# A change to a kernel

A Trainium2 kernel in raw Bass. Each change is traced through the code before it is run; then its result is given, and at the end why.

## The inputs

From the reference program:

~~~python
D_MODEL = 1024
BATCH = 1
SEQ = 1024
DEPTH = 1
CHUNK = 64
QUERY_BLOCK = 128
FOX_HEAD_DIM = 64
N_FOX_HEADS = (D_MODEL // 2) // FOX_HEAD_DIM
D_FOX = N_FOX_HEADS * FOX_HEAD_DIM
GDN_HEAD_DIM = 128
N_GDN_HEADS = (D_MODEL // 2) // GDN_HEAD_DIM
D_GDN = N_GDN_HEADS * GDN_HEAD_DIM
D_MIX = D_FOX + D_GDN
CONV_K = 4
D_FF = 4 * D_MODEL
EPS = 1e-6
PROJ_SIZES = (D_FOX, D_FOX, D_FOX, N_FOX_HEADS, D_GDN, D_GDN, D_GDN, N_GDN_HEADS, N_GDN_HEADS, D_GDN)
D_PROJ = sum(PROJ_SIZES)
kernel_name = "fox_gdn_hymba_sandwich_block"
_drawn_inputs = setup_inputs
def setup_inputs(seed: int = 0) -> dict:
    key = jax.random.key(seed)
    ks = jax.random.split(key, 16)
    f32 = jnp.float32
    def gain(k, n):
        return 1.0 + 0.1 * jax.random.normal(k, (n,), f32)
    x = jax.random.normal(ks[0], (BATCH, SEQ, D_MODEL), f32)
    pre_mix_norm = gain(ks[1], D_MODEL)
    w_in = jax.random.normal(ks[2], (D_MODEL, D_PROJ), f32) * D_MODEL ** -0.5
    fox_f_bias = 3.0 + 0.5 * jax.random.normal(ks[3], (N_FOX_HEADS,), f32)
    fox_out_norm = gain(ks[4], FOX_HEAD_DIM)
    gdn_conv_w = jax.random.normal(ks[5], (CONV_K, 3 * D_GDN), f32) * CONV_K ** -0.5
    gdn_a_log = jnp.log(jax.random.uniform(ks[6], (N_GDN_HEADS,), f32, 1.0, 16.0))
    dt = jnp.exp(jax.random.uniform(ks[7], (N_GDN_HEADS,), f32, np.log(1e-3), np.log(1e-1)))
    gdn_dt_bias = dt + jnp.log(-jnp.expm1(-dt))
    gdn_out_norm = gain(ks[8], GDN_HEAD_DIM)
    w_out = jax.random.normal(ks[9], (D_MIX, D_MODEL), f32) * D_MIX ** -0.5
    post_mix_norm = gain(ks[10], D_MODEL)
    pre_mlp_norm = gain(ks[11], D_MODEL)
    w_up = jax.random.normal(ks[12], (D_MODEL, D_FF), f32) * D_MODEL ** -0.5
    w_down = jax.random.normal(ks[13], (D_FF, D_MODEL), f32) * D_FF ** -0.5
    post_mlp_norm = gain(ks[14], D_MODEL)
    return {"x": x, "pre_mix_norm": pre_mix_norm, "w_in": w_in, "fox_f_bias": fox_f_bias,
            "fox_out_norm": fox_out_norm, "gdn_conv_w": gdn_conv_w, "gdn_a_log": gdn_a_log,
            "gdn_dt_bias": gdn_dt_bias, "gdn_out_norm": gdn_out_norm, "w_out": w_out,
            "post_mix_norm": post_mix_norm, "pre_mlp_norm": pre_mlp_norm, "w_up": w_up,
            "w_down": w_down, "post_mlp_norm": post_mlp_norm}
def setup_inputs(seed=0):
    import zlib
    import numpy as np
    out = dict(_drawn_inputs(seed))
    spreads = {}
    factors = {}
    for name, (base, spread) in spreads.items():
        noise = np.random.default_rng([zlib.crc32(name.encode()), seed]).standard_normal(out[name].shape)
        drawn = base * np.exp(spread * noise) if base else spread * noise
        out[name] = __import__('jax').numpy.asarray(drawn.astype(out[name].dtype))
    for name, factor in factors.items():
        out[name] = (out[name] * factor).astype(out[name].dtype)
    return out
~~~

## The kernel

This version passes the check below. Parts that the changes do not touch are left out, as marked.

~~~python
from contextlib import ExitStack
import itertools
import concourse.bass as bass
from concourse import mybir
F32 = mybir.dt.float32
F32R = mybir.dt.float32r
BF16 = mybir.dt.bfloat16
ALU = mybir.AluOpType
ACT = mybir.ActivationFunctionType
AX_X = mybir.AxisListType.X
P = 128
SEQ = 1024
D = 1024
KT = D // P
NT = SEQ // P
# ... lines 16 to 18 left out
CHUNK = 128
NCHUNK = SEQ // CHUNK
FOX_HEADS, FOX_DIM = 8, 64
GDN_HEADS, GDN_DIM = 4, 128
# ... lines 23 to 40 left out
PAIR_KINDS = [("FV", 0), ("GZ", 0), ("GQ", 0), ("FQ", 0), ("GK", 0), ("FK", 0), ("GV", 0),
# ... lines 42 to 50 left out
HT = NT // 2
IDENT, DECAY_MASK, LEVEL_MASK = 0, 1, 2
N_CONST = 2 + LEVELS
def numbered(names):
    return {name: n + 1 for n, name in enumerate(names)}
# ... lines 56 to 70 left out
    return what in ACT_READS or (what == "XR" and lev < LEVELS - 1)
FOX_TILES = [(h, hh, qb) for h in range(GDN_HEADS) for hh in range(2) for qb in range(NT)]
NFT = len(FOX_TILES)
# ... lines 74 to 80 left out
def at(engine, time, *item):
    PLAN[engine].append((time, item))
# ... lines 83 to 91 left out
        h, what, g, lev = name
        at("pe", t, "fill", name)
        if what in ("k", "q"):
# ... lines 95 to 122 left out
def plan_scan(h):
    length = PHASE if h + 1 < GDN_HEADS else LAST_PHASE
    for c in range(NCHUNK):
        t = (h + 1) * PHASE + (c + 0.3) * length / NCHUNK
        last = h == GDN_HEADS - 1
# ... lines 128 to 139 left out
        if c % 4 == 3:
            tail = ("gdn", h, c // 4)
            at("dve", t + 4.0, "tail_mean", tail)
            at("pool", t + 4.1, "tail_power", tail)
            for k in range(4):
                at("dve", t + (6.0 + 0.4 * k if last else 8.0 + 2.0 * k), "tail_norm", "gdn", (h, c - 3 + k))
def fox_weight(i):
    return 1.6 + 0.27 * FOX_TILES[i][2]
def plan_fox():
    total, share = sum(fox_weight(i) for i in range(NFT)), 0.84
    starts, done = [], 0.0
    for i in range(NFT + 2):
        part = done / total
        starts.append(FOX_START + part / share * (GDN_HEADS * PHASE - FOX_START) if part < share
                      else GDN_HEADS * PHASE + (part - share) / (1 - share) * LAST_PHASE)
        done += fox_weight(i) if i < NFT else 2.5
    at("act", 0.0, "k_hi", 0)
    at("dve", 0.0, "k_lo", 0)
    for i in range(NFT):
        b, nxt, end = starts[i], starts[i + 1], starts[i + 2]
        nk = FOX_TILES[i][2] + 1
        n, qb = divmod(i, NT)
# ... lines 162 to 171 left out
        if qb >= 4:
            at("pe", u, "turn", i, 1)
            at("dve" if FOX_CHUNK[(i, 1)] % 2 else "act", u + 0.55, "copy", i, 1)
        at("pe", u + 0.01, "pv", i, 0)
        v = max(nxt + 0.92 * length, u + 1.7)
        if qb >= 4:
# ... lines 178 to 184 stand in the diff
        if qb == 2 and 1 <= n < 2 * GDN_HEADS - 1:
            at("sp", b, "load", "fox", n + 1)
        if qb % HT == HT - 1:
# ... lines 188 to 195 stand in the diff
plan_fox()
ORDER = {engine: [item for _, item in sorted(items, key=lambda x: x[0])] for engine, items in PLAN.items()}
def numbered_of(engine, *kinds):
    return numbered([item for item in ORDER[engine] if item[0] in kinds])
FILLS = [item[1] for item in ORDER["pe"] if item[0] == "fill"]
FILL = numbered(FILLS)
ACT_PREP = numbered_of("act", "square", "read", "gl", "decay")
DVE_PREP = numbered_of("dve", "mean", "scale", "kb", "read")
POOL_PREP = numbered_of("pool", "power", "decay", "kd", "qd")
TAILS = [item[1] for item in ORDER["pool"] if item[0] == "tail_power"]
TAIL = numbered(TAILS)
MEAN = numbered([item[1] for item in ORDER["dve"] if item[0] == "tail_mean"])
NORM_SUM = numbered_of("dve", "mean")
K_SCALE = numbered_of("dve", "scale")
# ... lines 210 to 229 stand in the diff
    return (6, 7, 5, 4, 3) if f < IN_PRE else (1, 6, 7, 5, 2, 4, 3)
IN_SPLIT_ORDER, IN_UP_ORDER = list(IN_BEFORE), list(IN_BEFORE)
for _f in range(NPAIR):
    IN_SPLIT_ORDER += [(_f, i) for i in in_turns(_f)]
    IN_UP_ORDER += [(_f, i) for i in ((1, 6, 5, 7, 2, 4, 3) if _f == NPAIR - 1 else in_turns(_f))]
IN_UP, IN_SPLIT = numbered(IN_UP_ORDER), numbered(IN_SPLIT_ORDER)
# ... lines 236 to 243 left out
def in_splits_after(f, i):
    if f + 1 == NPAIR:
        return ()
    count, target = IN_SPLIT[(0, 3)], 0
    for g in range(f + 1):
        for j in in_turns(g):
            count = max(count, target)
            target = IN_SPLIT[(g + 1, j)] if (g + 1, j) not in IN_BEFORE else 0
            if (g, j) == (f, i):
                return IN_SPLIT_ORDER[count:max(count, target)]
# ... lines 254 to 262 left out
def wide(ap, n):
    return ap.unsqueeze(2).to_broadcast([ap.shape[0], ap.shape[1], n])
def stacked(ap, n):
    return ap.unsqueeze(1).to_broadcast([ap.shape[0], n, ap.shape[1]])
def build(nc, x, pre_mix_norm, w_in, fox_f_bias, fox_out_norm, gdn_conv_w, gdn_a_log,
# ... lines 268 to 274 left out
    with ExitStack() as ctx:
        def sem(name):
            return ctx.enter_context(nc.semaphore(name))
        ps = ctx.enter_context(nc.psum_tensor("ps", [P, 8 * 512], F32))
        def banks(first, count=1):
            return ps[:, first * 512:(first + count) * 512]
        def placed(name, at, shape, dt=F32):
            return nc.alloc_sbuf_tensor_at(name, shape, dt, offset=at)
        HK = KT // 2
# ... lines 284 to 292 left out
        fox_norm_row = placed("fox_norm_row", 144320, [P, FOX_DIM])
# ... lines 294 to 325 left out
        i_bt_hi = {i: placed(f"i_bt_hi{i}", at, [P, HK, HALF], F32R) for i, at in I_BT_AT.items()}
        i_bt_lo = {i: placed(f"i_bt_lo{i}", at + 8192, [P, HK, HALF], F32R) for i, at in I_BT_AT.items()}
# ... lines 328 to 331 left out
        i_ring_hi = {r: placed(f"i_ring_hi_{r}", at, [P, HK, P], F32R) for r, at in I_RING_AT.items()}
        i_ring_lo = {r: placed(f"i_ring_lo_{r}", at + 2048, [P, HK, P], F32R) for r, at in I_RING_AT.items()}
# ... lines 334 to 343 left out
        v_tok = [placed(f"v_tok{s}", 32896 - 4096 * s, [P, NT, P]) for s in range(2)]
# ... lines 345 to 353 left out
        k_first = placed("k_first", 159680, [P, SEQ], F32R)
        k_split = [placed(f"k_split{s}", 110720 + 4096 * s, [P, SEQ], F32R) for s in range(2)]
        cum_row = [placed(f"cum_row{s}", at, [P, SEQ]) for s, at in enumerate((123008, 118912))]
        probs = [placed(f"probs{s}", 127104 + 4096 * s, [P, SEQ]) for s in range(2)]
        probs_t = [placed(f"probs_t{s}", 135296 + 2048 * s, [P, 4, P]) for s in range(2)]
        q_hi = [placed(f"q_hi{s}", 139392 + 512 * s, [P, P], F32R) for s in range(2)]
# ... lines 360 to 366 stand in the diff
        sums = placed("sums", 146944, [P, 2, 4])
        means = placed("means", 146880, [P, 2, 4])
        powers = placed("powers", 146912, [P, 2, 4])
        k_scale = placed("k_scale", 146976, [P, 2, 4])
        q_sums = placed("q_sums", 147008, [P, 4])
        q_eps = placed("q_eps", 147040, [P, 2, NT])
        row_min = placed("row_min", SMALL + 64, [P, 2])
        row_sum = placed("row_sum", SMALL + 128, [P, 2, NT])
        fox_ss = placed("fox_ss", SMALL + 192, [P, 2, NT])
        fox_rr = placed("fox_rr", SMALL + 256, [P, 2, NT])
        fox_ms = placed("fox_ms", SMALL + 320, [P, 2, NT])
# ... lines 378 to 394 left out
        r_inv = placed("r_inv", 221120, [P, 2, 4, P])
        xb = placed("xb", 225216, [P, 2, 4, P])
        gate_ps = banks(6, 2)
        turned_ps = banks(4)
        fills = [banks(1), banks(2), banks(3)]
        scan_ps, late_scan, fox_s = banks(0), banks(1), banks(4, 2)
# ... lines 401 to 407 stand in the diff
            return bank(f).rearrange("p (t d) -> p t d", t=4)
        def turned_gates(row):
            return turned_ps.rearrange("p (t r) -> p t r", r=P)[:, :, row:row + GDN_HEADS].rearrange("p t h -> p h t")
        def side(f, s):
            return (o_top if s == 0 else o_bot)[f % 2]
        def tokens(n):
# ... lines 414 to 420 left out
        def mixed_fox(half, h):
            return mixed_half[half][:, :, h * P:(h + 1) * P]
        def mixed_gdn(half, h):
            return mixed_half[half][:, :, D_FOX + h * P:D_FOX + (h + 1) * P]
# ... lines 425 to 493 left out
        q_ready = sem("q_ready")
        fox_scored = sem("fox_scored")
        fox_max = sem("fox_max")
        fox_exp = sem("fox_exp")
        fox_turned = sem("fox_turned")
# ... lines 499 to 505 stand in the diff
        scale_step = sem("scale_step")
        tail_mean = sem("tail_mean")
        tail_power = sem("tail_power")
        z_normed = sem("z_normed")
        mixed_ready = sem("mixed_ready")
# ... lines 511 to 519 left out
        I_BT = numbered([(5, 0), (3, 0), (5, 1), (3, 1), (6, 0), (7, 0), (6, 1), (7, 1), (4, 2)])
# ... lines 521 to 532 left out
        POST = numbered(POST_ORDER)
        def x_banks(t):
            return banks(6 if t % 2 == 0 else 2, 2)
        def i_bank(f, which):
            return banks(4 * (f % 2) + "abcd".index(which))
# ... lines 538 to 559 left out
        def wait_read(eng, name):
# ... lines 561 to 565 left out
            else:
                eng.wait_ge(dve_prep, DVE_PREP[("kb" if what == "k" else "read", name)])
        def lane_moves(p, what):
            return 16 * ((2 * NBLOCK + 2) * p + {"blocks": NBLOCK, "in": NBLOCK + 1, "out": NBLOCK + 2, "t_low": 2 * NBLOCK + 2}[what])
        def heads_over(eng):
            eng.wait_ge(mixed_ready, len(NORMS))
# ... lines 572 to 682 left out
        UP, SPLIT = numbered(UP_ORDER), numbered(SPLIT_ORDER)
# ... lines 684 to 692 left out
        def splits_after(f, i):
            if f + 1 == FP:
                return ()
            count, target = SPLIT[(0, 3)], 0
            for g in range(f + 1):
                for j in up_turns(g):
                    count = max(count, target)
# ... lines 700 to 739 left out
        NSTEP = len(PASSES) * FP
# ... lines 741 to 770 left out
        def _(sp):
# ... lines 772 to 843 left out
            def load_kk(n):
                h, hh = divmod(n, 2)
# ... lines 846 to 850 left out
            def load_q2(n):
                h, hh = divmod(n, 2)
# ... lines 853 to 1069 left out
        def _(act):
# ... lines 1071 to 1142 left out
            def post(f, s):
                kind, _ = PAIR_KINDS[f]
# ... lines 1145 to 1153 left out
                else:
                    nc.scalar.activation(tile, tile, ACT.Copy, scale=FOX_DIM ** -0.5).then_inc(post_done, 1)
            for t in range(NT):
# ... lines 1157 to 1159 left out
                nc.scalar.activation(x_sq[:, :], x_in[t % 6][:, :], ACT.Square, accum_out=x_ss[:, t:t + 1]).then_inc(x_square, 1)
# ... lines 1161 to 1164 left out
                if t == 5:
                    act.wait_ge(gate_w_loaded, 48)
                    nc.scalar.activation(gate_w_hi[:, :, :], gate_w[:, :, :], ACT.Copy).then_inc(gate_w_hi_ready, 1)
# ... lines 1168 to 1208 left out
            def gates_out(half):
                act.wait_ge(gate_turned, 2 + half)
                act.wait_ge(gates_copied, 2 * half + 2)
                for kind, row in ((G_EXP, ROW_G), (G_REST, ROW_REST)):
                    nc.scalar.activation(gates_all[:, kind, :, half * HT:(half + 1) * HT], turned_gates(row), ACT.Exp).then_inc(gates_exp, 1)
            def k_hi(n):
# ... lines 1215 to 1219 left out
                nc.scalar.activation(k_parts(n)[:, :], kk_raw[:, :], ACT.Copy).then_inc(k_hi_ready, 1)
            def g_last_out(p):
# ... lines 1222 to 1224 left out
                last = decay[:, :, :].rearrange("p t d -> p (t d)")[:, CHUNK - 1::CHUNK]
# ... lines 1226 to 1232 left out
            def square(name):
                p, what, g, _ = name
# ... lines 1235 to 1237 left out
                if what == "k":
                    if p >= 1:
                        act.wait_ge(pool_prep, POOL_PREP[("kd", (p - 1, "knT", g, 0))])
                    nc.scalar.activation(kn[:, g, :, :], bank4(FILL[name] - 1), ACT.Square).then_inc(act_prep, 1)
# ... lines 1242 to 1244 left out
                nc.scalar.activation(q_sq[:, :, :], bank4(FILL[name] - 1), ACT.Square).then_inc(act_prep, 1)
            def read(name):
                p, what, g, _ = name
# ... lines 1248 to 1254 left out
                dst = {"fv": v_tok[s][:, four, :], "z": z_tok[s][:, four, :], "knT": knT[g][:, :, :],
# ... lines 1256 to 1259 left out
                if what == "z" and g == 0 and p >= 2:
                    act.wait_ge(mixed_ready, NORM[("gdn", (p - 2, NT - 1))])
                if what == "fv" and g == 0 and p >= 2:
                    act.wait_ge(fox_pv, last_chunk(16 * (p - 1) - 1) + 1)
                nc.scalar.activation(dst, bank4(FILL[name] - 1), ACT.Copy).then_inc(act_prep, 1)
            def p_chunk(i, c):
# ... lines 1266 to 1270 left out
                nc.scalar.activation(probs_t[0][:, 0:nb, :], fox_t(n)[:, 0:nb * P].rearrange("p (t d) -> p t d", t=nb), ACT.Copy).then_inc(pt_act, 1)
            def queries(i):
                n, qb = i // NT, i % NT
                if qb == 0:
# ... lines 1275 to 1279 left out
                nc.scalar.activation(q_hi[i % 2][:, :], q2[n % 2][:, qb * P:(qb + 1) * P], ACT.Copy).then_inc(q_hi_ready, 1)
            def fox_exps(i):
                nk = (FOX_TILES[i][2] + 1) * P
                n, qb = divmod(i, NT)
                act.wait_ge(fox_max, i + 1)
                if n >= 2 and qb % HT == 0:
                    act.wait_ge(tail_mean, MEAN[("fox", n - 2, qb // HT)])
                nc.scalar.activation(probs[i % 2][:, 0:nk], probs[i % 2][:, 0:nk], ACT.Exp, bias=row_min[:, i % 2:i % 2 + 1], scale=-1.0,
# ... lines 1288 to 1303 stand in the diff
                    act.wait_ge(late_out, LATE_OUT[(h, c)])
                    src = late_scan[:, 0:P]
                else:
                    act.wait_ge(state_ready, h * NCHUNK + c + 1)
                    src = scan_ps[:, 2 * P:3 * P]
                nc.scalar.activation(mixed_gdn(c // HT, h)[:, c % HT, :], src, ACT.Copy).then_inc(o_read, 1)
            def gdn_square(h, c):
                n = h * NCHUNK + c
                act.wait_ge(o_read, n + 1)
                if h >= 1 and c % HT == 0:
                    act.wait_ge(tail_mean, MEAN[("gdn", h - 1, c // HT)])
                if n >= 1:
                    act.wait_ge(gdn_square_done, n)
                nc.scalar.activation(sq_gdn[:, :], mixed_gdn(c // HT, h)[:, c % HT, :], ACT.Square,
                                     accum_out=gdn_ss[:, c:c + 1]).then_inc(gdn_square_done, 1)
            def w_hi_part(c):
# ... lines 1320 to 1323 left out
                nc.scalar.activation(big_hi[:, :, c * P:(c + 1) * P], w_out_raw[c % 7][:, :, :], ACT.Copy).then_inc(w_out_hi, 1)
            heads = iter(ORDER["act"])
            def take(count):
                for item in itertools.islice(heads, count):
                    kind, n = item[:2]
# ... lines 1329 to 1383 left out
            def m_hi_part(t):
# ... lines 1385 to 1387 left out
                nc.scalar.activation(m_hi[t % 2][:, :, :], mixed_banks(t).rearrange("p (k m) -> p k m", k=KT), ACT.Copy).then_inc(m_hi_ready, 1)
            def out_square(t):
# ... lines 1390 to 1392 left out
                nc.scalar.activation(y_buf[t % 2][:, :], out_banks(t), ACT.Square, accum_out=o_ss[:, t:t + 1]).then_inc(o_square, 1)
            def x_new_square(t):
                act.wait_ge(x_new_ready, t + 1)
                nc.scalar.activation(y_buf[t % 2][:, :], x_t[t % 2][:, :], ACT.Square, accum_out=o_ss[:, NT + t:NT + t + 1]).then_inc(o_square, 1)
            def h2_out(t):
                act.wait_ge(h2_turned, t + 1)
                if t < HT:
                    cols = slice(t * P, (t + 1) * P)
                    turned = banks(6, 2).rearrange("p (k m) -> p k m", k=KT)
                    nc.scalar.activation(ba_hi[:, :, cols], turned, ACT.Copy).then_inc(h2_hi_ready, 1)
                    nc.scalar.activation(h_raw[:, :, cols], turned, ACT.Copy).then_inc(h2_raw_ready, 1)
                else:
                    cols = slice((t - HT) * P, (t - HT + 1) * P)
                    nc.scalar.activation(h_b22[:, :, cols], banks(7).rearrange("p (k m) -> p k m", k=HK), ACT.Copy).then_inc(h2_raw_ready, 1)
            def up_hi(f, i):
# ... lines 1408 to 1424 left out
                nc.scalar.activation(ring_hi[r][:, :, :], up_weights(f, i), ACT.Copy).then_inc(u_hi_ready, 1)
            def bt_hi_part(i, part):
# ... lines 1427 to 1438 left out
                nc.scalar.activation(bt_hi[i][:, :, cols], bt_raw[i][:, :, cols], ACT.Copy).then_inc(bt_hi_ready, 1)
# ... lines 1440 to 1583 left out
        def _(dve):
# ... lines 1585 to 1700 left out
            def conv(f, a, b):
                for op in range(a, b):
# ... lines 1703 to 1708 left out
                    nc.vector.scalar_tensor_tensor(out=dst, in0=side(f, s)[:, n * HALF + tap:(n + 1) * HALF + tap], scalar=conv_tap(f, s, tap),
                                                   in1=dst, op0=ALU.mult, op1=ALU.add).then_inc(conv_step, 1)
# ... lines 1711 to 1714 left out
            def norm_mean(name):
                p, what, g, _ = name
                dve.wait_ge(act_prep, ACT_PREP[("square", name)])
                if what == "k":
                    nc.vector.tensor_reduce(sums[:, g, :], kn[:, g, :, :], AX_X, ALU.add).then_inc(norm_sum, 1)
# ... lines 1720 to 1722 left out
                nc.vector.tensor_reduce(q_sums[:, :], q_sq[:, :, :], AX_X, ALU.add).then_inc(norm_sum, 1)
                dve.wait_ge(norm_sum, NORM_SUM[("mean", name)])
                nc.vector.tensor_scalar(q_eps[:, p % 2, 4 * g:4 * g + 4], q_sums[:, :], EPS, GDN_DIM * GDN_DIM * EPS, ALU.add, ALU.mult).then_inc(dve_prep, 1)
            def norm_scale(name):
                p, _, g, _ = name
# ... lines 1728 to 1731 left out
                nc.vector.tensor_tensor(k_scale[:, g, :], k_scale[:, g, :], gates_all[:, BETA, p, four], ALU.mult).then_inc(scale_step, 1)
                dve.wait_ge(scale_step, 2 * K_SCALE[("scale", name)])
                nc.vector.tensor_tensor(kn[:, g, :, :], bank4(FILL[name] - 1), wide(k_scale[:, g, :], P), ALU.mult).then_inc(dve_prep, 1)
            def k_grown(name):
                p, _, g, _ = name
# ... lines 1737 to 1740 left out
                nc.vector.tensor_tensor(kbg[:, g, :, :], bank4(FILL[name] - 1), wide(gates_all[:, G_EXP, p, 4 * g:4 * g + 4], P), ALU.mult).then_inc(dve_prep, 1)
            def lane(tile, offset, *dims):
                return bass.AP(tile[:, :].tensor, offset, [[tile.shape[1], LANES]] + [list(d) for d in dims])
            def lanes(p, part):
                done = LANE_OPS * p
                if part == 0:
# ... lines 1747 to 1751 left out
                    nc.vector.tensor_tensor(lane(lane_p, 0, (2, 4), (1, 2)), lane(lane_n, 18, (68, 4), (1, 2)), lane(lane_t, 16, (68, 4), (0, 2)),
                                            ALU.mult).then_inc(lane_step, 1)
# ... lines 1754 to 1758 left out
                    nc.vector.tensor_tensor(lane(lane_p, 0, (2, 4), (1, 2)), lane(lane_t, 32, (68, 4), (1, 2)), lane(lane_t, 50, (68, 4), (0, 2)),
                                            ALU.mult).then_inc(lane_step, 1)
# ... lines 1761 to 1763 left out
                elif part == 1:
                    dve.wait_ge(lane_step, done + 6)
                    for m in range(2):
                        nc.vector.tensor_tensor(lane(lane_p, 64 * m, (16, 4), (4, 4), (1, 4)), lane(lane_n, 136 * m + 4, (1, 4), (0, 4), (16, 4)),
                                                lane(lane_t, 136 * m, (0, 4), (1, 4), (16, 4)), ALU.mult).then_inc(lane_step, 1)
                    dve.wait_ge(lane_step, done + 8)
                    nc.vector.tensor_reduce(lane(lane_x, 0, (1, 32)), lane(lane_p, 0, (4, 32), (1, 4)), AX_X, ALU.add).then_inc(lane_step, 1)
                    dve.wait_ge(lane_step, done + 9)
                    for m in range(2):
                        nc.vector.tensor_tensor(lane(lane_p, 64 * m, (16, 4), (4, 4), (1, 4)), lane(lane_t, 136 * m + 68, (16, 4), (0, 4), (1, 4)),
                                                lane(lane_x, 16 * m, (0, 4), (1, 4), (4, 4)), ALU.mult).then_inc(lane_step, 1)
# ... lines 1775 to 1777 left out
                elif part == 2:
                    dve.wait_ge(lane_step, done + 12)
                    nc.vector.tensor_tensor(lane(lane_p, 0, (64, 8), (8, 8), (1, 8)), lane(lane_n, 8, (1, 8), (0, 8), (16, 8)),
                                            lane(lane_t, 0, (0, 8), (1, 8), (16, 8)), ALU.mult).then_inc(lane_step, 1)
                    dve.wait_ge(lane_step, done + 13)
                    nc.vector.tensor_reduce(lane(lane_x, 0, (1, 64)), lane(lane_p, 0, (8, 64), (1, 8)), AX_X, ALU.add).then_inc(lane_step, 1)
                else:
                    dve.wait_ge(lane_step, done + 14)
                    nc.vector.tensor_tensor(lane(lane_p, 0, (64, 8), (8, 8), (1, 8)), lane(lane_t, 136, (16, 8), (0, 8), (1, 8)),
                                            lane(lane_x, 0, (0, 8), (1, 8), (8, 8)), ALU.mult).then_inc(lane_step, 1)
                    dve.wait_ge(lane_step, done + 15)
                    nc.vector.tensor_reduce(lane(lane_t, 128, (16, 8), (1, 8)), lane(lane_p, 0, (64, 8), (8, 8), (1, 8)), AX_X, ALU.add).then_inc(lane_step, 1)
            def read(name):
# ... lines 1791 to 1794 left out
                if what == "v":
# ... lines 1796 to 1798 left out
                    nc.vector.tensor_tensor(vb[:, g, :, :], src, wide(powers[:, g, :], P), ALU.mult).then_inc(dve_prep, 1)
                elif what == "X":
                    if p == 0:
                        dve.wait_ge(act_prep, ACT_PREP[("read", (0, "mask", 0, 0))])
                    nc.vector.tensor_tensor(xb[:, g, :, :], src, stacked(level_mask(lev), 4), ALU.mult).then_inc(dve_prep, 1)
                elif what == "N":
# ... lines 1805 to 1807 left out
                    nc.vector.scalar_tensor_tensor(out=n_low[:, g, :, :], in0=src, scalar=-1.0, in1=decay[:, four, :],
                                                   op0=ALU.mult, op1=ALU.mult).then_inc(dve_prep, 1)
                elif what == "A":
                    dve.wait_ge(act_prep, ACT_PREP[("decay", p)])
                    nc.vector.tensor_tensor(a_t[s][:, four, :], src, decay[:, four, :], ALU.mult).then_inc(dve_prep, 1)
# ... lines 1813 to 1819 left out
            def p_chunk(i, c):
# ... lines 1821 to 1825 left out
                nc.vector.tensor_copy(probs_t[1][:, 0:nb, :], fox_t(n)[:, 0:nb * P].rearrange("p (t d) -> p t d", t=nb)).then_inc(pt_dve, 1)
            def fox_scores(i):
# ... lines 1828 to 1833 left out
                nc.vector.tensor_tensor_reduce(out=probs[i % 2][:, 0:nk], in0=fox_s[:, 0:nk], in1=cum_row[n % 2][:, 0:nk], scale=-1.0,
                                               scalar=-LOWEST, op0=ALU.add, op1=ALU.min,
                                               accum_out=row_min[:, i % 2:i % 2 + 1]).then_inc(fox_max, 1)
# ... lines 1837 to 1839 left out
            def scan_state(h, c):
# ... lines 1841 to 1847 left out
                nc.vector.scalar_tensor_tensor(out=state[:, :], in0=state[:, :], scalar=g_last[h % 2][:, c:c + 1],
                                               in1=scan_ps[:, P:2 * P], op0=ALU.mult, op1=ALU.add).then_inc(state_ready, 1)
            def mean(tail):
                what, n, half = tail
                cols = slice(half * HT, (half + 1) * HT)
                if what == "gdn":
                    dve.wait_ge(gdn_square_done, n * NCHUNK + (half + 1) * HT)
# ... lines 1855 to 1871 stand in the diff
                o = mixed_gdn(c // HT, h)[:, c % HT, :]
                nc.vector.scalar_tensor_tensor(out=o, in0=o, scalar=gdn_ms[:, c:c + 1], in1=z_tok[h % 2][:, c, :],
                                               op0=ALU.mult, op1=ALU.mult).then_inc(mixed_ready, 1)
            heads = iter(ORDER["dve"])
            def take(count):
                for item in itertools.islice(heads, count):
                    kind, n = item[:2]
# ... lines 1879 to 1882 left out
                    elif kind == "kb":
                        k_grown(n)
                    elif kind == "lane":
                        lanes(n, item[2])
# ... lines 1887 to 1890 left out
                    elif kind == "copy":
                        p_chunk(n, item[2])
                    elif kind == "k_lo":
                        k_lo(n)
                    elif kind == "v_new":
                        scan_v_new(n, item[2])
                    elif kind == "state":
                        scan_state(n, item[2])
                    elif kind == "tail_mean":
                        mean(n)
                    elif n == "fox":
                        fox_norm(*item[2])
                    else:
                        gdn_norm(*item[2])
# ... lines 1905 to 1950 left out
            def out_mean(t, second):
                col = NT * second + t
                dve.wait_ge(o_square, 2 * t + 1 + second)
                nc.vector.tensor_scalar(o_ms[:, col:col + 1], o_ss[:, col:col + 1], 1.0 / D, EPS, ALU.mult, ALU.add).then_inc(o_mean, 1)
            def out_norm(t):
# ... lines 1956 to 1958 left out
                nc.vector.scalar_tensor_tensor(out=y_buf[t % 2][:, :], in0=out_banks(t), scalar=o_rs[:, t:t + 1], in1=post_mix_row[:, :],
                                               op0=ALU.mult, op1=ALU.mult).then_inc(y_done, 1)
# ... lines 1961 to 1964 left out
            def h2_norm(t):
                dve.wait_ge(o_power, 2 * t + 2)
                nc.vector.scalar_tensor_tensor(out=y_buf[t % 2][:, :], in0=x_t[t % 2][:, :], scalar=o_rs[:, NT + t:NT + t + 1], in1=pre_mlp_row[:, :],
                                               op0=ALU.mult, op1=ALU.mult).then_inc(h2_normed, 1)
# ... lines 1969 to 1972 left out
            def bt_lo_part(i, part):
                cols = BT_COLS[part]
                dve.wait_ge(bt_hi_ready, BT[(i, part)])
# ... lines 1976 to 2113 left out
        def _(pool):
# ... lines 2115 to 2179 left out
            def k_decayed(name):
                p, _, g, _ = name
# ... lines 2182 to 2192 left out
            def queries(i):
                n, qb = i // NT, i % NT
# ... lines 2195 to 2199 left out
            def power(tail):
                what, n, half = tail
# ... lines 2202 to 2327 left out
        def _(pe):
            def turn_x(t):
# ... lines 2330 to 2332 left out
                for k in range(KT):
                    last = nc.tensor.transpose(x_banks(t)[:, k * P:(k + 1) * P], x_n[t % 2][:, k * P:(k + 1) * P], ident)
                last.then_inc(x_turned, 1)
            def in_up(f, i):
# ... lines 2337 to 2367 left out
                for k in range(HK):
                    nc.tensor.matmul(acc, i_ring_hi[r][:, k, :], b_hi[:, k, :], start=(first and k == 0), stop=False, skip_group_check=True)
                    nc.tensor.matmul(acc, i_ring_hi[r][:, k, :], b_lo[:, k, :], start=False, stop=False, skip_group_check=True)
                    last = nc.tensor.matmul(acc, i_ring_lo[r][:, k, :], b_hi[:, k, :], start=False, stop=(k == HK - 1), skip_group_check=True)
                last.then_inc(i_done, 1)
            def gate_products(half, terms):
                acc = gate_ps[:, half * HALF:(half + 1) * HALF]
                for n, (first_k, b_hi, b_lo) in enumerate(terms):
                    if half == 1 and n >= 1:
                        pe.wait_ge(x_bt_lo, I_BT[(5 if n == 1 else 3, 1)])
                    for k in range(HK):
# ... lines 2379 to 2381 left out
                        last = nc.tensor.matmul(acc, w_lo, b_hi[:, k, :], start=False, stop=(n == len(terms) - 1 and k == HK - 1))
                last.then_inc(gate_done, 1)
            def turn_gates(half):
# ... lines 2385 to 2391 left out
                for t in range(HT):
                    cols = slice((half * HT + t) * P, (half * HT + t + 1) * P)
                    last = nc.tensor.transpose(turned_ps[:, t * P:(t + 1) * P], gate_rows[:, cols], ident)
                last.then_inc(gate_turned, 1)
# ... lines 2396 to 2410 left out
            def four_products(f, lhs, rhs):
                for i in range(4):
                    last = nc.tensor.matmul(bank(f)[:, i * P:(i + 1) * P], lhs(i), rhs(i), start=True, stop=True)
                last.then_inc(filled, 1)
            def four_turned(f, src):
                for i in range(4):
                    last = nc.tensor.transpose(bank(f)[:, i * P:(i + 1) * P], src(i), ident)
                last.then_inc(filled, 1)
            def prep(name):
# ... lines 2420 to 2432 left out
                if what == "mask":
                    for i, tile in enumerate(level_masks()):
                        last = nc.tensor.transpose(bank(f)[:, i * P:(i + 1) * P], tile, ident)
                    last.then_inc(filled, 1)
# ... lines 2437 to 2485 left out
            def fills_read():
                for name in FILLS[-NFILL_BANKS:]:
                    wait_read(pe, name)
            def scores(i):
                n, qb = i // NT, i % NT
                pe.wait_ge(q_ready, i + 1)
                if qb == 0:
# ... lines 2493 to 2499 left out
                nk = (qb + 1) * P
# ... lines 2501 to 2504 left out
                nc.tensor.matmul(fox_s[:, qb * P:nk], ident_bf[:, :], causal_bf[:, :], start=False, stop=True,
# ... lines 2506 to 2508 left out
            def turn(i, c):
# ... lines 2510 to 2512 left out
                if TURN_BEFORE[n] is not None:
                    wait_copied(TURN_BEFORE[n])
                if n == LATE_TURNS[0]:
                    fills_read()
                for kb in range(4 * c, min(4 * c + 4, FOX_TILES[i][2] + 1)):
                    last = nc.tensor.transpose(fox_t(n)[:, (kb - 4 * c) * P:(kb - 4 * c + 1) * P], probs[i % 2][:, kb * P:(kb + 1) * P], ident)
                last.then_inc(fox_turned, 1)
            def times_v(i, c):
# ... lines 2521 to 2534 stand in the diff
                s, n = h % 2, h * NCHUNK + c
                pe.wait_ge(state_ready, h * NCHUNK + c)
                if (h, c - 1) not in LATE_OUT:
                    pe.wait_ge(o_read, n)
                if c == 1:
# ... lines 2540 to 2544 left out
            def scan_second(h, c):
# ... lines 2546 to 2558 left out
                if late and c == 0:
                    fills_read()
# ... lines 2561 to 2569 left out
            def take(count):
                for item in itertools.islice(heads, count):
                    kind, n = item[:2]
# ... lines 2573 to 2576 left out
                    elif kind == "turn":
                        turn(n, item[2])
                    elif kind == "pv":
                        times_v(n, item[2])
                    elif kind == "scan_v":
                        scan_first(n, item[2])
                    else:
                        scan_second(n, item[2])
# ... lines 2585 to 2596 left out
            take(None)
            pe.wait_ge(w_out_lo, KT)
            def turn_mixed(t):
                pe.wait_ge(mixed_ready, norms_of(t))
                if t == 0:
                    pe.wait_ge(fox_max, NFT)
# ... lines 2603 to 2609 stand in the diff
                    last = nc.tensor.transpose(mixed_banks(t)[:, k * P:(k + 1) * P], mixed_tile(t)[:, k * P:(k + 1) * P], ident)
                last.then_inc(m_turned, 1)
            def turn_h2(t):
                pe.wait_ge(h2_normed, t + 1)
                if t >= 1:
                    pe.wait_ge(h2_lo_ready, t)
                for k in range(KT):
                    last = nc.tensor.transpose(banks(6, 2)[:, k * P:(k + 1) * P], y_buf[t % 2][:, k * P:(k + 1) * P], ident)
                last.then_inc(h2_turned, 1)
            turn_mixed(0)
            for t in range(NT):
# ... lines 2621 to 2625 left out
                for n in range(2):
                    acc = banks(2 * (t % 2) + n)
                    cols = slice(n * HALF, (n + 1) * HALF)
                    for k in range(KT):
                        nc.tensor.matmul(acc, m_hi[t % 2][:, k, :], big_hi[:, k, cols], start=(k == 0), stop=False)
                        nc.tensor.matmul(acc, m_hi[t % 2][:, k, :], big_lo[:, k, cols], start=False, stop=False)
                        last = nc.tensor.matmul(acc, m_lo[t % 2][:, k, :], big_hi[:, k, cols], start=False, stop=(k == KT - 1))
                last.then_inc(out_done, 1)
                if t >= 1:
                    turn_h2(t - 1)
            def up(f, i):
# ... lines 2637 to 2639 left out
                acc = banks((0, 4, 5)[f]) if (f, i) in BEFORE else c_bank(f, acc)
# ... lines 2641 to 2675 left out
                for k in range(HK):
                    nc.tensor.matmul(acc, ring_hi[r][:, k, :], b_hi[:, k, :], start=(first and k == 0), stop=False, skip_group_check=True)
                    nc.tensor.matmul(acc, ring_hi[r][:, k, :], b_lo[:, k, :], start=False, stop=False, skip_group_check=True)
                    last = nc.tensor.matmul(acc, ring_lo[r][:, k, :], b_hi[:, k, :], start=False, stop=(k == HK - 1), skip_group_check=True)
                last.then_inc(up_done, 1)
# ... lines 2681 to 2706 left out
            for n in range(NSTEP - LAST):
                p, kf = divmod(n, FP)
                pe.wait_ge(d_lo_ready, 2 * n + 2)
                for m in range(HT):
                    if kf == 0:
                        banks_ready(p, m)
                    last = d_product(n, m, kf == 0 and p in (0, 3), kf == FP - 1)
                    if n == FP - 1 and m < HT - 1:
                        last.then_inc(p1_tile_done, 1)
                last.then_inc(d_done, 1)
            for m in range(HT):
                for n in range(NSTEP - LAST, NSTEP):
                    if m == 0:
                        pe.wait_ge(d_lo_ready, 2 * n + 2)
                    last = d_product(n, m, False, n == NSTEP - 1)
                last.then_inc(d_tile_done, 1)
# ... lines 2723 to 2760 left out
~~~

## The check

Each version is built for the chip and then run in the instruction-level simulator with its race detector on. The run must end, and the outputs must be finite and agree with the reference within bounds. A version can fail by a data race, a semaphore race, a deadlock, NaN or inf, wrong values, a read of memory that it has not written, or a refusal by the build. The simulator fills memory that was never written with NaN and refuses most reads of bytes that still belong to an earlier tile.

## Change 1, to the kernel above

~~~diff
--- before.py
+++ after.py
@@ -178,7 +178,8 @@
             at("pe", v, "pv", i, 1)
         else:
             v = u
-        at("act", v + 0.7, "out", i)
+        if qb % HT == HT - 1:
+            at("act", v + 0.7, "out", i)
         if qb == 4 and n + 1 < 2 * GDN_HEADS:
             at("act", b + 0.5, "k_hi", n + 1)
             at("dve", b + 1.8, "k_lo", n + 1)
@@ -188,8 +189,7 @@
             tail = ("fox", n, qb // HT)
             at("dve", v + 1.9, "tail_mean", tail)
             at("pool", v + 2.0, "tail_power", tail)
-            for k in range(HT):
-                at("dve", v + (3.6 + 0.3 * k if i == NFT - 1 else 5.0 + 1.5 * k), "tail_norm", "fox", (n, qb - HT + 1 + k))
+            at("dve", v + (3.6 if i == NFT - 1 else 6.0), "tail_norm", "fox", (n, qb // HT))
 for _p in range(GDN_HEADS):
     plan_prep(_p)
     plan_scan(_p)
@@ -210,20 +210,17 @@
 FOX_RR = numbered([tail for tail in MEAN if tail[0] == "fox"])
 NORMS = [item[1:] for item in ORDER["dve"] if item[0] == "tail_norm"]
 NORM = numbered(NORMS)
+FOX_NORM = numbered([norm for norm in NORMS if norm[0] == "fox"])
 _items = ORDER["pe"]
 _free = max(n for n, item in enumerate(_items) if item[0] == "fill")
 LATE_SCANS = [item[1:] for item in _items[_free:] if item[0] == "scan_o"]
 LATE_TURNS = [FOX_CHUNK[item[1:]] for item in _items[_free:] if item[0] == "turn"]
-LATE_TILES = [item[1] for item in _items[_free:] if item[0] == "pv" and item[2] == 0]
 LATE_OUT = numbered(LATE_SCANS)
 def turn_bank(n):
     return 3 if n in LATE_TURNS and n % 2 == 1 else 6
-def out_bank(i):
-    return 2 if i in LATE_TILES and i % 2 == 1 else 7
 TURN_BEFORE = {n: max((m for m in range(n) if turn_bank(m) == turn_bank(n)), default=None) for n in range(NFC)}
-OUT_BEFORE = {i: max((j for j in range(i) if out_bank(j) == out_bank(i)), default=None) for i in range(NFT)}
 def norms_of(t):
-    return max(count for (_, (_, tile)), count in NORM.items() if tile == t)
+    return max(count for (what, (_, part)), count in NORM.items() if part == (t if what == "gdn" else t // HT))
 IN_PRE = 2
 IN_BEFORE = [(0, 1), (1, 1), (0, 2), (1, 2)]
 def in_turns(f):
@@ -360,7 +357,6 @@
         q_lo = [placed(f"q_lo{s}", 140416 + 512 * s, [P, P], F32R) for s in range(2)]
         state = placed("state", 141440, [P, P])
         v_new = placed("v_new", 141952, [P, P])
-        sq_fox = placed("sq_fox", 142464, [P, FOX_DIM])
         sq_gdn = placed("sq_gdn", 142720, [P, P])
         SMALL = 143232
         g_last = [placed(f"g_last{s}", SMALL + 32 * s, [P, NCHUNK]) for s in range(2)]
@@ -401,7 +397,9 @@
         def fox_t(n):
             return banks(turn_bank(n))
         def fox_o(i):
-            return banks(out_bank(i))
+            return banks(7)[:, i % NT * FOX_DIM:(i % NT + 1) * FOX_DIM]
+        def fox_o4(n, half):
+            return banks(7)[:, half * HT * FOX_DIM:(half + 1) * HT * FOX_DIM].rearrange("p (t d) -> p t d", t=HT)
         def bank(f):
             return fills[f % NFILL_BANKS]
         def bank4(f):
@@ -499,7 +497,9 @@
         pt_act = sem("pt_act")
         pt_dve = sem("pt_dve")
         fox_pv = sem("fox_pv")
+        fox_copied = sem("fox_copied")
         fox_read = sem("fox_read")
+        fox_scaled = sem("fox_scaled")
         gdn_square_done = sem("gdn_square_done")
         rr_ready = sem("rr_ready")
         norm_sum = sem("norm_sum")
@@ -1288,16 +1288,16 @@
                                      accum_out=row_sum[:, n % 2, qb:qb + 1]).then_inc(fox_exp, 1)
             def fox_out(i):
                 h, hh, qb = FOX_TILES[i]
+                half = qb // HT
                 act.wait_ge(fox_pv, last_chunk(i) + 1)
-                if i == 0:
+                if i == HT - 1:
                     for s in range(2):
                         act.wait_ge(proj_stored[s], stores_of(NPAIR - 2 + s))
-                if i == HT:
+                if i == NT - 1:
                     act.wait_ge(filled, FILL[(0, "v", 1, 0)])
-                nc.scalar.activation(mixed_fox(qb // HT, h)[:, qb % HT, hh * FOX_DIM:(hh + 1) * FOX_DIM], fox_o(i)[:, 0:FOX_DIM], ACT.Copy)
-                if i >= 1:
-                    act.wait_ge(fox_read, i)
-                nc.scalar.activation(sq_fox[:, :], fox_o(i)[:, 0:FOX_DIM], ACT.Square, accum_out=fox_ss[:, hh, qb:qb + 1]).then_inc(fox_read, 1)
+                nc.scalar.activation(mixed_fox(half, h)[:, :, hh * FOX_DIM:(hh + 1) * FOX_DIM], fox_o4(i // NT, half), ACT.Copy).then_inc(fox_copied, 1)
+                act.wait_ge(fox_copied, i // HT + 1)
+                nc.scalar.activation(fox_o4(i // NT, half), fox_o4(i // NT, half), ACT.Square).then_inc(fox_read, 1)
             def o_out(h, c):
                 n = h * NCHUNK + c
                 if (h, c) in LATE_OUT:
@@ -1855,17 +1855,19 @@
                     nc.vector.tensor_tensor(gdn_ms[:, cols], gdn_ss[:, cols], q_eps[:, n % 2, cols], ALU.add).then_inc(tail_mean, 1)
                     return
                 r, rr = row_sum[:, n % 2, cols], fox_rr[:, n % 2, cols]
-                dve.wait_ge(fox_read, n * NT + (half + 1) * HT)
+                dve.wait_ge(fox_read, 2 * n + half + 1)
+                nc.vector.tensor_reduce(fox_ss[:, n % 2, cols], fox_o4(n, half), AX_X, ALU.add).then_inc(rr_ready, 1)
                 nc.vector.scalar_tensor_tensor(out=rr, in0=r, scalar=FOX_DIM * EPS, in1=r, op0=ALU.mult, op1=ALU.mult).then_inc(rr_ready, 1)
-                dve.wait_ge(rr_ready, FOX_RR[tail])
+                dve.wait_ge(rr_ready, 2 * FOX_RR[tail])
                 nc.vector.tensor_tensor(fox_ms[:, n % 2, cols], fox_ss[:, n % 2, cols], rr, ALU.add).then_inc(tail_mean, 1)
-            def fox_norm(n, qb):
+            def fox_norm(n, half):
                 h, hh = divmod(n, 2)
-                dve.wait_ge(tail_power, TAIL[("fox", n, qb // HT)])
+                dve.wait_ge(tail_power, TAIL[("fox", n, half)])
                 dve.wait_ge(masks_ready, 4)
-                o = mixed_fox(qb // HT, h)[:, qb % HT, hh * FOX_DIM:(hh + 1) * FOX_DIM]
-                nc.vector.scalar_tensor_tensor(out=o, in0=o, scalar=fox_ms[:, n % 2, qb:qb + 1], in1=fox_norm_row[:, :],
-                                               op0=ALU.mult, op1=ALU.mult).then_inc(mixed_ready, 1)
+                o = mixed_fox(half, h)[:, :, hh * FOX_DIM:(hh + 1) * FOX_DIM]
+                nc.vector.tensor_tensor(o, o, wide(fox_ms[:, n % 2, half * HT:(half + 1) * HT], FOX_DIM), ALU.mult).then_inc(fox_scaled, 1)
+                dve.wait_ge(fox_scaled, FOX_NORM[("fox", (n, half))])
+                nc.vector.tensor_tensor(o, o, stacked(fox_norm_row[:, :], HT), ALU.mult).then_inc(mixed_ready, 1)
             def gdn_norm(h, c):
                 dve.wait_ge(tail_power, TAIL[("gdn", h, c // HT)])
                 dve.wait_ge(z_normed, h + 1)
@@ -2521,14 +2523,12 @@
                 n, (h, hh, qb) = FOX_CHUNK[(i, c)], FOX_TILES[i]
                 wait_copied(n)
                 if c == 0:
-                    if OUT_BEFORE[i] is not None:
-                        pe.wait_ge(fox_read, OUT_BEFORE[i] + 1)
-                    if i == LATE_TILES[0]:
-                        fills_read()
+                    if i >= NT and qb % HT == 0:
+                        pe.wait_ge(tail_mean, MEAN[("fox", i // NT - 1, qb // HT)])
                     if hh == 0 and qb == 0:
                         pe.wait_ge(act_prep, ACT_PREP[("read", (h, "fv", 1, 0))])
                 for kb in range(4 * c, min(4 * c + 4, qb + 1)):
-                    last = nc.tensor.matmul(fox_o(i)[:, 0:FOX_DIM], probs_t[n % 2][:, kb - 4 * c, :], v_tok[h % 2][:, kb, hh * FOX_DIM:(hh + 1) * FOX_DIM],
+                    last = nc.tensor.matmul(fox_o(i), probs_t[n % 2][:, kb - 4 * c, :], v_tok[h % 2][:, kb, hh * FOX_DIM:(hh + 1) * FOX_DIM],
                                             start=(kb == 0), stop=(kb == qb))
                 last.then_inc(fox_pv, 1)
             def scan_first(h, c):
@@ -2603,7 +2603,7 @@
                     pe.wait_ge(state_ready, GDN_HEADS * NCHUNK)
                     pe.wait_ge(o_read, GDN_HEADS * NCHUNK)
                 elif t == 1:
-                    pe.wait_ge(fox_read, NFT)
+                    pe.wait_ge(tail_mean, MEAN[("fox", 2 * GDN_HEADS - 1, 1)])
                 if t >= 2:
                     pe.wait_ge(m_lo_ready, t)
                 for k in range(KT):
~~~

### Trace

1. The hunks, in diff order.
- `plan_fox`: `out` is planned only for qb 3 and 7; there is one fox `tail_norm` per half, keyed `(n, qb // HT)`.
- Tables: `FOX_NORM` is added, `LATE_TILES`, `out_bank` and `OUT_BEFORE` go, `norms_of` maps a fox part to `t // HT`.
- `sq_fox` is removed from SBUF.
- `fox_o(i)` becomes a 64-column slice of bank 7 and `fox_o4` a 256-column half of it. Bank 2 is no longer used here.
- Semaphores `fox_copied` and `fox_scaled` are added.
- `fox_out`: one Copy of four tiles into `mixed_fox`, then a Square in place in PSUM.
- `mean`: a `tensor_reduce` of `fox_o4` into `fox_ss`; `rr_ready` counts two per tail.
- `fox_norm`: two products over four tiles.
- `times_v`: the `fox_read` and `fills_read` waits go; a `tail_mean` wait comes in at qb 0 and 4 for i >= 8.
- `turn_mixed(1)`: waits `tail_mean` instead of `fox_read`.

2. Do the counts agree? `fox_out` runs at i = 3, 7, 11, ..., 63. `act.wait_ge(fox_copied, i // HT + 1)` gives 1, 2, 3, ..., 16, one increment each. `dve.wait_ge(fox_read, 2 * n + half + 1)` gives 1 for (0,0), 2 for (0,1), 16 for (7,1). `rr_ready` gets two increments per fox mean, and the wait is `2 * FOX_RR[tail]`. `fox_scaled` counts with `FOX_NORM` in DVE order. Every count matches.

3. Do the norm counts reach the users? `NORM` keys are `("fox", (n, half))` and `("gdn", (h, c))`. `norms_of(t)` takes gdn parts equal to t and fox parts equal to t // 4, so `norms_of(0)` covers all half-0 fox norms. `fox_norm(*item[2])` receives `(n, half)`. Consistent.

4. Are the operands legal? The Square writes fp32 to PSUM from ScalarE, which the Trainium skill's PSUM page allows for 4-byte dtypes. The reduce has one PSUM input. `wide` of a [128, 4] slice gives [128, 4, 64], `stacked` of [128, 64] gives [128, 4, 64], and both match `o`. `fox_norm`'s second product waits for the first through `fox_scaled`. `fox_ss` is written by the reduce before the add, behind `rr_ready`. Nothing is read unwritten: the four tiles of a half are complete, since `act.wait_ge(fox_pv, last_chunk(i) + 1)` covers the last of them.

5. Do accumulation groups disturb each other in bank 7? Each tile's first matmul has `start=(kb == 0)`, which clears the bits of the whole bank. That hurts only if tile i+1 starts between `pv(i,0)` and `pv(i,1)`. The `fox_pv` waits count chunks in tile order, so an interleaved order would already have miscounted; completed tiles keep their data because only bits are cleared. Tiles run one after another, so the sums stand.

6. Are the bytes of a half protected from reuse? Tile 8 (n = 1, qb 0) writes columns 0-63 and waits `MEAN[("fox", 0, 0)]`, after the reduce of half 0. Tile 12 writes columns 256-319 and waits `MEAN[("fox", 0, 1)]`. By address, the reuse is ordered.

7. Is the bank itself protected? All eight tiles of a head now sit in bank 7 on all 128 partitions, and three engines use it. The PSUM page states that two engines on one bank and quadrant at once collide even at disjoint columns, and that the guard must be by bank.
   First trip: tiles 0 to 3 fill columns 0-255, `out(3)` reads and squares them on ACT, and `mean(("fox",0,0))` reduces them on DVE. Tile 4 then does `nc.tensor.matmul(fox_o(i), ...)` into columns 256-319 of the same bank. Its waits are `wait_copied(n)` and, because i = 4 < NT, no `tail_mean` wait. The removed line `pe.wait_ge(fox_read, OUT_BEFORE[i] + 1)` held it until the readout of tile 3.

8. Could `wait_copied` order it indirectly? Tiles 0-3 have one chunk each, so tile 4's first chunk is number 4, an even one. The printed rule for second chunks puts odd on DVE and even on ACT; if the hidden line for first chunks does the same, ACT makes this copy. If the plan puts `out(3)` ahead of that copy, ACT's FIFO would order Copy and Square before `pv(4,0)`. That says nothing of the DVE reduce. `tail_mean` is planned at v + 1.9 on DVE, after `out`, and chunk 4's copy does not depend on it. The chain to chunk 4 goes through DVE only at `fox_scores(4)`; whether that comes after the reduce in DVE order depends on plan lines that are left out.

9. The second boundary is looser. Tile 7 ends at v >= nxt + 0.92 * length, `out(7)` is at v + 0.7, and its mean at v + 1.9, beyond the end of the slot. `pv(8,0)` waits for `MEAN[("fox", 0, 0)]`, the half read long before, not for (0,1). So PE may write columns 0-63 of bank 7 while ACT copies or squares columns 256-511, or DVE reduces them. The same occurs at i = 12 against half 0 of n = 1, whose wait names n = 0's half 1. Of 15 half boundaries, each has no direct wait for the immediately preceding readout.

10. Does the unchanged code respect banks rather than bytes? `gates_out` has `act.wait_ge(gates_copied, 2 * half + 2)` before reading `turned_ps`, and `scan_first` waits `o_read` before writing a bank whose columns 256-383 ACT reads. Both fit a rule per bank, though left-out lines could give them another reason.

11. Remaining places. `turn_mixed(1)` waits for the last fox mean, hence for the last reader of bank 7. Moving the `proj_stored` wait to i = 3 and the `filled` wait to i = 7 keeps each before the first `mixed_fox` write of its half. No wait cycle appears: `pv(8,0)` waits on a mean that needs only tiles 0-3.

12. Weighing: counts, shapes, values and addresses hold. The fault is that PE's writes of the next half share bank 7 with the ACT and DVE readout of the previous half, with no direct wait between them. A detector that treats a bank conflict as a race should report it early in the fox tiles. The remaining doubt is whether hidden plan order closes every boundary, or whether only overlapping bytes are compared.

Verdict before the run: it fails with a data race (chance of passing: 24 in 100).

### Result

The version failed with a data race.

~~~text
PsumBankConflict: PSUM bank conflict (core 0): PE WRITE(ps) and the earlier DVE READ(ps) both use PSUM bank 7, partitions 0-31, and nothing orders them: the earlier instruction is DVE instruction #350 and engine PE is only synchronized with DVE instructions through #344.
Prior Instruction I-4852 : DVE TensorReduce wait:S[fox_read]>=1 out=[dt.float32@fox_ss_187_set:[[16, 128], [1, 4]]] in=[dt.float32@ps_set+3584:[[4096, 128], [64, 4], [1, 64]]] op=AluOpType.add axis=AxisListType.X  update:S[rr_ready]++1
Current Instruction I-10227 :  PE Matmult wait:S[pt_act]>=3 out=[dt.float32@ps_set+3840:[[4096, 128], [1, 64]]] in=[dt.float32@v_tok0_143_set:[[1024, 128], [1, 64]], dt.float32@probs_t0_168_set:[[512, 128], [1, 128]]] start_tensor_calc=True stop_tensor_calc=False tile_size=(128, 128) tile_position=(0, 0) 
~~~

## Trying a fix

Steps 7 and 8 name it: I-4852 is `mean(("fox", 0, 0))`'s reduce of bank 7, columns 0-255, and I-10227 is tile 4's first matmul at byte 3840 minus 3584, column 64: tile 1. So `times_v` also needs the wait within the half, since no printed wait covers i = 4 or tile 1.

~~~diff
--- before.py
+++ after.py
@@ -156,4 +156,5 @@
     at("act", 0.0, "k_hi", 0)
     at("dve", 0.0, "k_lo", 0)
+    freed = 0.0
     for i in range(NFT):
         b, nxt, end = starts[i], starts[i + 1], starts[i + 2]
@@ -173,5 +174,5 @@
             at("pe", u, "turn", i, 1)
             at("dve" if FOX_CHUNK[(i, 1)] % 2 else "act", u + 0.55, "copy", i, 1)
-        at("pe", u + 0.01, "pv", i, 0)
+        at("pe", max(u + 0.01, freed) if qb % HT == 0 else u + 0.01, "pv", i, 0)
         v = max(nxt + 0.92 * length, u + 1.7)
         if qb >= 4:
@@ -188,5 +189,6 @@
         if qb % HT == HT - 1:
             tail = ("fox", n, qb // HT)
-            at("dve", v + 1.9, "tail_mean", tail)
+            at("dve", v + 0.75, "tail_mean", tail)
+            freed = v + 0.76
             at("pool", v + 2.0, "tail_power", tail)
             at("dve", v + (3.6 if i == NFT - 1 else 6.0), "tail_norm", "fox", (n, qb // HT))
@@ -2524,6 +2526,6 @@
                 wait_copied(n)
                 if c == 0:
-                    if i >= NT and qb % HT == 0:
-                        pe.wait_ge(tail_mean, MEAN[("fox", i // NT - 1, qb // HT)])
+                    if i >= HT and qb % HT == 0:
+                        pe.wait_ge(tail_mean, MEAN[("fox", (i - HT) // NT, (i - HT) // HT % 2)])
                     if hh == 0 and qb == 0:
                         pe.wait_ge(act_prep, ACT_PREP[("read", (h, "fv", 1, 0))])
~~~

placeholder Chance of passing: 50 in 100.

The patched version passed the check.

The pass confirms the wait on the half just read out, which orders that readout before the next half's first write on any plan order that does not deadlock; the patched version was not run on a chip. It gives up PE's overlap with that readout. The `freed` and `v + 0.75` hunks guess at left-out plan lines, and no run tested them alone. The forecast gives a chance and no reason. "at byte 3840 minus 3584, column 64: tile 1" is false: the offsets count fp32 elements, giving column 256, tile 4.

## Why change 1 failed

The deciding rule is on the Trainium skill's PSUM page: guard by bank and quadrant, not by address. Before the change, `pe.wait_ge(fox_read, OUT_BEFORE[i] + 1)` held each tile until ACT had read out the previous tile in its bank, and DVE read no fox output tile (`fox_o`) in PSUM.

The slip is between halves only. The try's "or tile 1" is wrong: tiles 1 to 3 are written before anything reads their half, and in later halves the wait at the half's first tile covers them through PE's order.

That page measures a TensorE write overlapping a VectorE read as `PSUM_COLLISION` with wrong read data, so a run on a chip would meet that error whenever the two overlap (not run).

The trace in hindsight. The trace's verdict was right. Step 7 decided it, naming tile 4 against the readout of half 0 by bank.

Step 8 says the chain to chunk 4 "goes through DVE only at `fox_scores(4)`". `turn` also has `wait_copied(TURN_BEFORE[n])`, which for chunk 4 likely means chunk 3, an odd chunk and so a DVE copy. The plan line for a tile's first chunk is left out, but printed lines settle its copier: ACT's `p_chunk` writes `probs_t[0]`, DVE's writes `probs_t[1]`, and `times_v` reads `probs_t[n % 2]`.

The result settles that step's open question: nothing ordered the reduce first. Step 9's boundaries at i = 8 and 12 were not reported, and the wait of the patched version closes both.

To carry over. When PSUM outputs are packed as column slices into one bank, check each new write against every other engine's reads and writes of any column of that bank in the same partition quadrants, not only against accesses to the same columns.
